# A change to a kernel

A Trainium2 kernel in Tile. Each change is traced through the code before it is run; then its result is given, and at the end why.

## The inputs

From the reference program:

~~~python
D_MODEL = 1024
BATCH = 1
SEQ = 512
DEPTH = 1
DEC_BATCH = 1
DEC_SEQ = 1024
PAST_LEN = 128
D_POOL = D_MODEL // 2
D_RWKV = D_MODEL - D_POOL
POOL_WINDOWS = (2, 4, 8, 16)
N_POOL_GROUPS = len(POOL_WINDOWS)
POOL_GROUP = D_POOL // N_POOL_GROUPS
HEAD_DIM = 64
N_HEADS = D_RWKV // HEAD_DIM
R_DECAY = 64
R_AAA = 64
R_GATE = 160
N_DIR = 2
D_FF = 2816
P_RWKV = 3 * D_RWKV + N_DIR * R_DECAY + N_DIR * R_AAA + R_GATE
P_IN = D_POOL + P_RWKV
N_MOD = 9
RMS_EPS = 1e-6
GN_EPS = 64e-5
L2_EPS = 1e-12
kernel_name = "hybrid_pool_rwkv7_macaron_encoder"
_drawn_inputs = setup_inputs
def setup_inputs(seed: int = 0) -> dict:
    key = jax.random.key(seed)
    ks = iter(jax.random.split(key, 48))
    f32 = jnp.float32
    nrm = lambda shape, scale: scale * jax.random.normal(next(ks), shape, f32)
    L, D, F = DEPTH, D_MODEL, D_FF
    return {
        "x_prompt": nrm((BATCH, SEQ, D), 1.0),
        "x_sample": nrm((DEC_BATCH, DEC_SEQ, D), 1.0),
        "c_prompt": nrm((BATCH, D), 1.0),
        "c_sample": nrm((DEC_BATCH, D), 1.0),
        "ada_w": nrm((L, D, N_MOD * D), 0.5 * D ** -0.5),
        "ada_b": nrm((L, N_MOD * D), 0.01),
        "n1_pre": 1.0 + nrm((L, D), 0.05),
        "n1_post": 1.0 + nrm((L, D), 0.05),
        "f1_w1": nrm((L, D, F), D ** -0.5),
        "f1_w3": nrm((L, D, F), D ** -0.5),
        "f1_w2": nrm((L, F, D), F ** -0.5),
        "nm_pre": 1.0 + nrm((L, D), 0.05),
        "nm_post": 1.0 + nrm((L, D), 0.05),
        "w_in": nrm((L, D, P_IN), D ** -0.5),
        "shift_mu": jax.random.uniform(next(ks), (L, P_RWKV), f32),
        "pool_w": nrm((L, N_POOL_GROUPS, POOL_GROUP, POOL_GROUP), POOL_GROUP ** -0.5),
        "pool_scale": 1.0 + nrm((L, D_POOL), 0.1),
        "w0": -1.0 + nrm((L, N_DIR, D_RWKV), 0.5),
        "w2": nrm((L, N_DIR, R_DECAY, D_RWKV), R_DECAY ** -0.5),
        "a0": nrm((L, N_DIR, D_RWKV), 0.5),
        "a2": nrm((L, N_DIR, R_AAA, D_RWKV), 0.5 * R_AAA ** -0.5),
        "g2": nrm((L, R_GATE, D_RWKV), R_GATE ** -0.5),
        "k_k": 0.85 + nrm((L, D_RWKV), 0.05),
        "k_a": 1.0 + nrm((L, D_RWKV), 0.05),
        "r_k": nrm((L, D_RWKV), 0.5),
        "lnx_g": 1.0 + nrm((L, D_RWKV), 0.05),
        "lnx_b": nrm((L, D_RWKV), 0.01),
        "w_out": nrm((L, D, D), D ** -0.5),
        "n2_pre": 1.0 + nrm((L, D), 0.05),
        "n2_post": 1.0 + nrm((L, D), 0.05),
        "f2_w1": nrm((L, D, F), D ** -0.5),
        "f2_w3": nrm((L, D, F), D ** -0.5),
        "f2_w2": nrm((L, F, D), F ** -0.5),
    }
def setup_inputs(seed=0):
    import zlib
    import numpy as np
    out = dict(_drawn_inputs(seed))
    spreads = {}
    factors = {'ada_b': 4.013,
     'n1_pre': 4.813,
     'n1_post': 6.992,
     'nm_pre': 2.693,
     'nm_post': 3.946,
     'pool_scale': 13.205,
     'w2': 3.737,
     'k_k': 64.0,
     'k_a': 4.307,
     'lnx_g': 64.0,
     'lnx_b': 64.0,
     'n2_pre': 5.64,
     'n2_post': 7.981,
     'w0': 6.266}
    for name, (base, spread) in spreads.items():
        noise = np.random.default_rng([zlib.crc32(name.encode()), seed]).standard_normal(out[name].shape)
        drawn = base * np.exp(spread * noise) if base else spread * noise
        out[name] = __import__('jax').numpy.asarray(drawn.astype(out[name].dtype))
    for name, factor in factors.items():
        out[name] = (out[name] * factor).astype(out[name].dtype)
    return out
~~~

## The kernel

This version passes the check below. Parts that the changes do not touch are left out, as marked.

~~~python
import math
from contextlib import ExitStack
import concourse.bass as bass
import concourse.tile as tile
from concourse import mybir
from concourse.masks import make_identity
from concourse._compat import with_exitstack
F32 = mybir.dt.float32
F32R = mybir.dt.float32r
I32 = mybir.dt.int32
AF = mybir.ActivationFunctionType
ALU = mybir.AluOpType
PSUM = bass.MemoryType.PSUM
DRAM = bass.MemoryType.DRAM
P = 128
D = 1024
KT = D // P
DFF = 2816
NF = DFF // P
TB = 512
L = 64
NC = TB // L
DECAY_C = math.exp(-0.5)
# ... lines 24 to 26 left out
WINDOWS = (2, 4, 8, 16)
# ... lines 28 to 34 left out
def encoder_kernel(ctx, tc, x_prompt, x_sample, c_prompt, c_sample, ada_w, ada_b, n1_pre, n1_post,
# ... lines 36 to 39 left out
    V, S, G, T = nc.vector, nc.scalar, nc.gpsimd, nc.tensor
# ... lines 41 to 46 left out
    mp = ctx.enter_context(tc.tile_pool(name="main", bufs=1))
# ... lines 48 to 56 left out
    def mt(shape, tag, bufs, dt=F32, pool=None):
        return (pool or mp).tile(shape, dt, name=nm(tag), tag=tag, bufs=bufs)
    def pt(shape, tag, bufs, pool=None):
        return (pool or pm).tile(shape, F32, name=nm(tag), tag=tag, bufs=bufs)
    class Proc:
        def __init__(self, gen, prio):
            self.gen, self.prio, self.ready, self.cond = gen, prio, 0.0, None
# ... lines 64 to 91 left out
    def has(*k):
        return lambda: all(x in flags for x in k)
# ... lines 94 to 114 left out
        G.affine_select(out=mask[64 * half:64 * half + 64, 0, :], in_=mask[64 * half:64 * half + 64, 0, :],
                        pattern=[[1, L]], compare_op=ALU.is_gt, fill=0.0, base=0, channel_multiplier=-1)
        G.affine_select(out=mask[64 * half:64 * half + 64, 1, :], in_=mask[64 * half:64 * half + 64, 1, :],
                        pattern=[[1, L]], compare_op=ALU.is_ge, fill=0.0, base=0, channel_multiplier=-1)
# ... lines 119 to 123 left out
    for gi, w in enumerate(WINDOWS):
# ... lines 125 to 174 left out
        V.tensor_scalar(muh, mu, 0.5, None, op0=ALU.mult)
        V.tensor_scalar(w0h, vB[:, 20:36], 0.5, None, op0=ALU.mult)
        V.tensor_scalar(kah, kav, 0.5, None, op0=ALU.mult)
# ... lines 178 to 181 left out
    coef = ct([P, 9, KT, 2], name="coef")
    def ada_finish(g):
# ... lines 184 to 187 left out
        post = lambda o, m, i, c: V.scalar_tensor_tensor(coef[:, o], m, c, vec(i), ALU.mult, ALU.mult)
# ... lines 189 to 203 left out
    def ada_gen(pool, groups, lag, hook=None):
        items = [(g, kt) for g in groups for kt in range(KT)]
        tiles = {}
        def load(i):
            if i < len(items):
                g, kt = items[i]
                n = 2048 if g < 4 else 1024
                t = mt([P, 2048], "ada", 3, pool=pool)
                nc.sync.dma_start(t[:, 0:n], ada_w[0, kt * P:(kt + 1) * P, g * 2048:g * 2048 + n])
                tiles[i] = t
# ... lines 214 to 216 left out
        for i, (g, kt) in enumerate(items):
# ... lines 218 to 228 left out
            if kt == KT - 1:
                if mr is None:
                    mr = mt([P, TB], "modrow", 1, pool=pool)
                    G.memset(mr, 0.0)
                for j in range(nch):
                    S.activation(mr[32 * j:32 * j + 2, :], po[32 * j:32 * j + 2, :], AF.Copy)
# ... lines 235 to 238 left out
                msl = slice(16 * g, 16 * g + 4 * nch)
# ... lines 240 to 245 left out
        flags.add(("ada", groups[-1]))
    class WStream:
        def __init__(self, items):
            self.items, self.raw, self.out = items, {}, {}
# ... lines 250 to 290 stand in the diff
    zcols += [("p", j, j * P) for j in range(4)]
    NAHEAD = 5
    def z_order(ahead):
        o = [("z", c, [0]) for c in range(ahead)] + [("z", c, [1]) for c in range(ahead)]
        for c in range(ahead, len(zcols)):
            if c == max(ahead, 4):
                o.append(("g",))
# ... lines 298 to 306 stand in the diff
    def take(k):
        yield lambda: k not in held
        held.add(k)
    def give(k):
        held.remove(k)
    def rsqrt(x, n, tag="ry", bufs=2):
        t = mt([P, 16], "rt", 2)
        y = mt([P, 16], tag, bufs)
        V.tensor_scalar(t[:, 0:n].bitcast(I32), x.bitcast(I32), 1, None, op0=ALU.logical_shift_right)
        V.tensor_scalar(y[:, 0:n].bitcast(I32), t[:, 0:n].bitcast(I32), -1, 0x5F3759DF, op0=ALU.mult, op1=ALU.add)
        for _ in range(4):
            V.scalar_tensor_tensor(t[:, 0:n], y[:, 0:n], -0.5, x, ALU.mult, ALU.mult)
            V.tensor_tensor(t[:, 0:n], t[:, 0:n], y[:, 0:n], ALU.mult)
# ... lines 320 to 336 stand in the diff
            ms = mt([P, 16], "ms", 2)
            V.tensor_scalar(ms[:, 0:4], pr[:, 0:4], 1.0 / D, RMS_EPS, op0=ALU.mult, op1=ALU.add)
            self.r = rsqrt(ms[:, 0:4], 4, "rstat", 6)
    def bcast(r):
# ... lines 341 to 343 left out
        rb = mt([P, TB], "rb", 1)
        S.activation(rb, pb, AF.Copy)
        return rb
    NB = 3
    GROUP = (1, 1, 0)
    xs = [dt_([KT, P, TB], "xs") for _ in range(NB)]
# ... lines 350 to 355 stand in the diff
        nc.sync.dma_start(t, src[kt])
        return t
    def xget_of(src):
        nxt = {0: xload(src, 0)}
        def get(kt):
            if kt + 1 < KT:
                nxt[kt + 1] = xload(src, kt + 1)
            return nxt.pop(kt)
        return get
    def h_tiles(key, pool=None):
        hbuf[key] = (mt([P, KT, TB], "hh", 1, F32R, pool), mt([P, KT, TB], "hl", 1, F32R, pool))
        return hbuf[key]
    def prenorm(key, stat, xget, ci, g, pool=None, fast=False):
        yield from take("norm")
        rb = bcast(stat)
        yield 440, 1500
# ... lines 372 to 384 stand in the diff
        acc = mt([P, TB], "xacc", 1, pool=pool)
        def load(tt):
            xt = mt([P, D], "xst", 2, pool=pool)
            nc.sync.dma_start(xt, XIN[b][tt * P:(tt + 1) * P, :])
            return xt
        nxt = load(0)
        yield 0, 6000
        for tt in range(4):
            xt, nxt = nxt, (load(tt + 1) if tt < 3 else None)
            tsl = slice(tt * P, (tt + 1) * P)
            for hf in range(2):
                px = pt([P, TB], "sM", 2, pool=ps)
                for k4 in range(4):
                    kt = hf * 4 + k4
                    tr(px[:, k4 * P:(k4 + 1) * P], xt[:, kt * P:(kt + 1) * P], ident)
                if keep is not None:
                    xo = keep[:, hf * 4:hf * 4 + 4, tsl]
                else:
# ... lines 403 to 409 stand in the diff
                    V.tensor_tensor(acc[:, tsl], sq[:, 0, :], sq[:, 1, :], ALU.add)
                else:
                    V.tensor_tensor(sq[:, 0, :], sq[:, 0, :], sq[:, 1, :], ALU.add)
                    V.tensor_tensor(acc[:, tsl], acc[:, tsl], sq[:, 0, :], ALU.add)
                yield 440, 1500
        sq = Sumsq()
        sq.acc = acc
        sq.finish()
        stats[("x1", b)] = sq.r
        yield 20, 2000
        flags.add(("x1", b))
    def mm3(out, w, h, sl, first, last):
        (wh, wl), (hh, hl) = w, h
        mm(out, wh[:, sl], hh, start=first, stop=False)
        mm(out, wh[:, sl], hl, start=False, stop=False)
# ... lines 425 to 431 stand in the diff
        yield from take("norm")
        sq.finish()
        yield 20, 2200
        rb = bcast(sq.r)
        yield 440, 1300
        sq2 = Sumsq()
        xget = xget_of(xs[b])
        for kt in range(KT):
            xk = xget(kt)
            V.tensor_tensor(y[:, kt, :], y[:, kt, :], rb, ALU.mult)
            V.scalar_tensor_tensor(y[:, kt, :], y[:, kt, :], coef[:, ci, kt, g:g + 1], xk, ALU.mult, ALU.add)
            if not last:
                nc.sync.dma_start(xs[b][kt], y[:, kt, :])
                sq2.add(y[:, kt, :])
                yield 0, 1900
            else:
                yield 0, 1400
# ... lines 449 to 455 stand in the diff
        if last:
            pass
        else:
            yield 0, 1500
# ... lines 460 to 462 left out
        give("acc")
        give("norm")
        flags.add((stage, b))
    def ffn_gen(b, which, key, on_h_free=None, ypool=None):
        yield has(key)
        yield lambda: not zq and "zfin" not in held
        hh, hl = hbuf[key]
        y = None
# ... lines 471 to 481 stand in the diff
            S.activation(gh, s, AF.Copy)
            V.tensor_tensor(gl, s, gh.bitcast(F32), ALU.subtract)
            gt[f] = (gh, gl)
        sq = Sumsq()
        def yacc(c):
# ... lines 487 to 497 stand in the diff
                    S.activation(y[:, d, :], py, AF.Copy)
                else:
                    V.tensor_tensor(y[:, d, :], y[:, d, :], py, ALU.add)
                if c == NF // 2 - 1:
                    sq.add(y[:, d, :])
                yield 1300, 0
            del gt[2 * c], gt[2 * c + 1]
        NCH = NF // 2
        for c in range(NCH):
            yield from uv(2 * c)
            if c and c < NCH - 1:
                yield from yacc(c - 1)
            yield from uv(2 * c + 1)
        if on_h_free:
            on_h_free()
        yield from yacc(NCH - 2)
        yield from take("acc")
        yield from yacc(NCH - 1)
        ybuf[(which, b)] = y
        spawn(post_gen(b, "x%d" % (2 if which == 1 else 4), y, sq, 2 if which == 1 else 8, last=(which == 2)), 1)
    GT = (TB, 2 * TB)
    zs = [{k: dt_([n, P, GT[g]], f"z{k}{g}") for k, n in
           (("r", 4), ("k", 4), ("v", 4), ("kk", 4), ("w", 1), ("a", 1), ("g", 4))} for g in range(2)]
# ... lines 521 to 525 left out
    def z_finish(g, blocks, kind, j, zt, zw_, gt):
        TT = GT[g]
# ... lines 528 to 530 left out
        if kind == "p":
            w_ = WINDOWS[j]
# ... lines 533 to 540 left out
            V.tensor_tensor(cur[:, PAD:PAD + w_ // 2], cur[:, PAD:PAD + w_ // 2], edge[:, j, 0, 0:w_ // 2], ALU.mult)
            if w_ > 2:
                e = w_ // 2 - 1
                V.tensor_tensor(cur[:, PAD + TT - e:PAD + TT], cur[:, PAD + TT - e:PAD + TT],
                                edge[:, j, 1, 0:e], ALU.mult)
            V.scalar_tensor_tensor(mid, cur[:, PAD:PAD + TT], 1.0 / w_, mid, ALU.mult, ALU.subtract)
            yield 0, 2500
# ... lines 548 to 554 stand in the diff
            return
        if kind == "gw":
            for jj in range(4):
                for i, b in enumerate(blocks):
                    pg = pt([P, TB], "y", 2)
                    sl = slice(jj * P, (jj + 1) * P)
# ... lines 561 to 567 stand in the diff
            return
        mi = {"r": j, "k": 4 + j, "v": 8 + j, "w": 12, "a": 13, "g": 14}.get(kind)
        zo = zw_("zout")
        out = zo[:, 0:TT]
        pr = slice(96, 128) if kind == "g2" else slice(0, P)
# ... lines 573 to 576 left out
        S.activation(out[pr], mid[pr], AF.Copy, scale=mcol1)
# ... lines 578 to 580 left out
        if kind == "w":
            S.activation(out, out, AF.Tanh)
            nc.sync.dma_start(Z["w"][0], out)
        if kind in ("g", "g2"):
            S.activation(out[pr], out[pr], AF.Tanh, scale=0.5)
# ... lines 586 to 588 left out
        if kind == "k":
            kr = zw_("zsum")[:, 0:TT]
            S.activation(kr, out, AF.Copy, scale=kkv[:, j:j + 1])
            sq = zw_("zsq")
# ... lines 593 to 597 left out
            ss = mt([P, 16], "ms", 2)
# ... lines 599 to 612 left out
    def zfin_gen(g):
        while True:
# ... lines 615 to 622 left out
            yield from f
            zq.pop(0)
            held.discard("zfin")
    def z_gen(g, order, blocks, keys, zp, on_h_free=None):
        TT = GT[g]
        tags = z_tags(zp)
        zw_ = lambda tag: mt([P, TT + 2 * PAD], *tags[tag], pool=zp)
# ... lines 630 to 632 left out
        last = len(order) - 1
        for oi, x in enumerate(order):
            if x[0] != "z":
                gt["w"] = mt([P, KT, TB], "y", 1)
                nc.sync.dma_start(gt["w"][:, 0, :], g2[0, 0:P, :])
                nc.sync.dma_start(gt["w"][96:128, 1, :], g2[0, P:P + 32, :])
                nc.sync.dma_start(gt["w"][:, 2, :].rearrange("p (g f) -> p g f", g=4), pool_w[0].rearrange("g c d -> c g d"))
                zq.append(z_finish(g, blocks, "gw", 0, None, zw_, gt))
                continue
            kind, j, c0 = zcols[x[1]]
# ... lines 643 to 649 stand in the diff
                G.memset(zt[:, 0:PAD], 0.0)
                G.memset(zt[:, PAD + TT:TT + 2 * PAD], 0.0)
            zt = raw[x[1]]
            for i in todo:
                yield has(keys[i])
                pz = pt([P, TB], "u" if (x[1] + i) % 2 == 0 else "v", 1)
                yield from dense(pz, w, hbuf[keys[i]])
                S.activation(zt[:, PAD + i * TB:PAD + (i + 1) * TB], pz, AF.Copy)
            if oi == last and on_h_free:
                on_h_free()
            if todo[-1] == len(blocks) - 1:
                zq.append(z_finish(g, blocks, kind, j, zt, zw_, gt))
        zq.append(None)
    class ScanBufs:
        def __init__(self, sp):
            self.sp = sp
            f = lambda shape, n: sp.tile(shape, F32, name=nm(n), tag=n, bufs=1)
            self.AR = f([P, 2, 2, 4, 2, L], "AR")
            self.BKt = f([P, 2, 2, 4, P], "BKt")
            self.UV = f([P, 2, 2, 4, 2, L], "UV")
            self.MM = f([P, 32, 2, L], "MM")
# ... lines 671 to 677 stand in the diff
            self.yT, self.bq = {}, {}
    GL = 4 * L
    def st_(sb, shape, tag, bufs=1):
        return sb.sp.tile(shape, F32, name=nm(tag), tag=tag, bufs=bufs)
    def cview(ap):
        a = [list(x) for x in ap.ap]
        s_, n_ = a[-1]
        return bass.AP(tensor=ap.tensor, offset=ap.offset, ap=a[:-1] + [[s_ * L, n_ // L], [s_, L]])
    def scan_prep(sb, g):
# ... lines 687 to 693 stand in the diff
        def load(n):
            if n >= len(groups):
                return None
            p, hf, gi = groups[n]
            ld = {}
            t = 2 * hf + gi
            toks = [slice(b * GL, (b + 1) * GL) for b in (t, nblk - 1 - t)]
            ld["wa"] = st_(sb, [P, 2, GL], "in_wa")
            for i, k_ in enumerate(("w", "a")):
                for d in range(2):
                    nc.sync.dma_start(ld["wa"][64 * d:64 * d + 64, i, :], Z[k_][0][64 * d:64 * d + 64, toks[d]])
            for k_ in ("k", "kk", "r"):
                ld[k_] = st_(sb, [P, 2, GL], "in_" + k_)
                for d in range(2):
                    nc.sync.dma_start(ld[k_][:, d, :], Z[k_][p][:, toks[d]])
            ld["vp"] = st_(sb, [P, 2, L + GL], "vp")
            G.memset(ld["vp"][:, :, 0:L], 0.0)
            nc.sync.dma_start(ld["vp"][:, 0, L:], Z["v"][p][:, toks[0]])
            ld["vin"] = st_(sb, [P, GL], "vin")
            nc.sync.dma_start(ld["vin"], Z["v"][p][:, toks[1]])
            return ld
        yield has(("z", g))
        ld = load(0)
        yield 0, 4000
        flat = lambda x: x.rearrange("p d l -> p (d l)")
# ... lines 719 to 728 stand in the diff
            fs = slice(p * P, (p + 1) * P)
            sg = st_(sb, [P, 2, GL], "sg")
            ta = st_(sb, [P, 2, GL], "ta")
            for i, (dst, wt, o) in enumerate(((sg, w2s, 0), (ta, a2s, 8))):
                for d in range(2):
                    rows = slice(64 * d, 64 * d + 64)
                    pl = pt([P, TB], "sM", 2, pool=ps)
                    mm(pl[:, 0:GL], wt[rows, fs], ld["wa"][rows, i, :])
                    S.activation(dst[:, d, :], pl[:, 0:GL], AF.Tanh,
                                 bias=w0h[:, o + 4 * d + p:o + 4 * d + p + 1], scale=0.5)
                yield 860, 1000
            cs = st_(sb, [P, 2, GL], "cs")
            V.tensor_scalar(sg, sg, 0.5, 0.5, op0=ALU.mult, op1=ALU.add)
            for d in range(2):
                V.tensor_tensor_scan(rd[d](cs[:, d, :]), rst[:, 0:GL], rd[d](sg[:, d, :]), 0.0, ALU.mult, ALU.add)
            kd = ld["wa"]
            G.tensor_scalar(kd, ta, kah[:, p:p + 1], kam[:, p:p + 1], op0=ALU.mult, op1=ALU.add)
# ... lines 746 to 751 stand in the diff
            BK = st_(sb, [P, 4, 2, L], "BK")
            def bk(d):
                V.scalar_tensor_tensor(BK[:, :, 0, :], cview(rd[d](ta[:, d, :])), 0.5, cview(rd[d](pinv[:, d, :])),
                                       ALU.mult, ALU.mult)
                V.tensor_tensor(BK[:, :, 1, :], cview(rd[d](kd[:, d, :])), cview(rd[d](pinv[:, d, :])), ALU.mult)
            bk(0)
            for d in range(2):
                q = sb.bq[p][:, blks[d] * GL:(blks[d] + 1) * GL]
                if t >= nh:
                    tq = ta[:, 0, :]
                    V.scalar_tensor_tensor(tq, kd[:, d, :], rkv[:, p:p + 1], ld["r"][:, d, :], ALU.mult, ALU.mult)
                    G.tensor_tensor(q, q, tq, ALU.add)
                else:
                    V.scalar_tensor_tensor(q, kd[:, d, :], rkv[:, p:p + 1], ld["r"][:, d, :], ALU.mult, ALU.mult)
            yield 0, 2000
# ... lines 767 to 777 stand in the diff
                    tr(pk[:, c * P:(c + 1) * P], ld["vp"][:, d, c * L:c * L + P], ident)
                S.activation(UV[64:128, gi, d].rearrange("p c h f -> p (c h f)"), pk[64:128, :], AF.Copy)
                yield 440, 500
            for d in range(2):
                pk = pt([P, TB], "sM", 2, pool=ps)
                for c in range(4):
                    tr(pk[:, c * P:(c + 1) * P], BK[:, c, :, :].rearrange("p s l -> p (s l)"), ident)
                S.activation(BKt[:, gi, d].rearrange("p c f -> p (c f)"), pk, AF.Copy)
                yield 440, 500
                pM = [pt([P, TB], "sM", 2, pool=ps) for h in range(2)]
                for c in range(4):
                    for h in range(2):
                        hs_ = slice(64 * h, 64 * h + 64)
                        mm(pM[h][:, c * P:(c + 1) * P], BK[hs_, c, :, :].rearrange("p s l -> p (s l)"),
                           AR[hs_, gi, d, c, :, :].rearrange("p s l -> p (s l)"))
                if d == 0:
                    bk(1)
                for h in range(2):
                    u0 = gi * 16 + d * 8 + h * 4
                    V.tensor_tensor(MM[:, u0:u0 + 4].rearrange("p c s l -> p c (s l)"),
                                    pM[h].rearrange("p (c f) -> p c f", f=P),
                                    mask.rearrange("p s l -> p (s l)").unsqueeze(1).to_broadcast([P, 4, P]), ALU.mult)
                if d == 0:
                    nld = load(n + 1)
                yield 1700, 1500
            ld = nld
            if gi == 0:
                continue
            V.transpose(NX[0:32], MM[0:32, :, 0, 0:32].rearrange("p u t -> p t u"))
            V.transpose(NX[32:64], MM[32:64, :, 0, 32:64].rearrange("p u t -> p t u"))
            yield 0, 2300
            for j in range(30, 0, -1):
                k_ = 31 - j
                tmp = sb.iw[64:128]
                t3 = tmp[:, 0:k_ * j].rearrange("p (t s) -> p t s", s=j)
                V.tensor_tensor(t3, NX[:, j:j + 1, 0:j].to_broadcast([64, k_, j]),
# ... lines 814 to 820 stand in the diff
            V.transpose(MM[32:64, :, 0, 32:64].rearrange("p u t -> p t u"), NX[32:64])
            V.transpose(MM[0:32, :, 0, 0:32].rearrange("p u t -> p t u"), NX[0:32])
            yield 0, 3000
            for b in range(2):
                pg = pt([P, TB], "sM", 2, pool=ps)
                for u in range(16):
                    mm(pg[32:64, u * 32:u * 32 + 32], MM[0:32, 16 * b + u, 0, 32:64], XG[0:32, 16 * b + u, :])
                S.activation(XG[32:64, 16 * b:16 * b + 16].rearrange("p u i -> p (u i)"), pg[32:64, :], AF.Copy)
                yield 350, 600
            for b in range(2):
                pe = pt([P, TB], "sM", 2, pool=ps)
                for u in range(16):
                    mm(pe[0:32, u * 32:u * 32 + 32], XG[32:64, 16 * b + u, :], MM[32:64, 16 * b + u, 0, 32:64])
                S.activation(MM[0:32, 16 * b:16 * b + 16, 0, 32:64], pe[0:32, :].rearrange("p (u i) -> p u i", i=32),
                             AF.Copy)
                flags.add(("inv", g, m, b))
                yield 550, 600
# ... lines 838 to 844 stand in the diff
            for hf in range(nh):
                m = p * nh + hf
                for c8 in range(8):
                    gi, c = c8 // 4, c8 % 4
                    if c == 0:
                        yield has(("inv", g, m, gi))
                    zero = hf == 0 and c8 == 0
                    lastc = hf == nh - 1 and c8 == 7
                    us = [gi * 16 + d * 8 + h * 4 + c for h in range(2)]
                    if not zero:
                        mm(Wp, AR[:, gi, d, c, 0, :], SBD[:, d, :], stop=False)
                    for h in range(2):
                        mm(Wp[:, h * L:(h + 1) * L], MM[64:128, us[h], 0, :], UV[64:128, gi, d, c, h, :], start=zero)
                    wsb = sb.iw[0:64, d * P:(d + 1) * P]
# ... lines 859 to 865 stand in the diff
                    S.activation(UV[0:64, gi, d, c].rearrange("p h f -> p (h f)"), Up, AF.Copy)
                    yield 240, 700
                    if not lastc:
                        for h in range(2):
                            hs_ = slice(64 * h, 64 * h + 64)
                            mm(bank[hs_, 0:L], BKt[:, gi, d, c, hs_], UV[:, gi, d, c, h, :])
                    yo = 256 + c * L
                    if not zero:
                        mm(bank[:, yo:yo + L], SBD[:, d, :], AR[:, gi, d, c, 1, :], stop=False)
                    for h in range(2):
                        mm(bank[64 * h:64 * h + 64, yo:yo + L], UV[:, gi, d, c, h, :], MM[:, us[h], 1, :], start=zero)
# ... lines 877 to 883 stand in the diff
                                V.scalar_tensor_tensor(SBD[hs_, d, hs_], bank[hs_, 0:L], pl_, s0p[hs_, hs_],
                                                       ALU.mult, ALU.add)
# ... lines 886 to 891 stand in the diff
                        if t >= nh:
                            V.tensor_tensor(o, o, bank[:, 256:512], ALU.add)
                        else:
                            S.activation(o, bank[:, 256:512], AF.Copy)
                        flags.add(("st", g, m, gi, d))
                    yield 700, 900
    def scan_post(sb, g):
        nblk = GT[g] // GL
        nh = nblk // 2
        Z = zs[g]
        for p in range(4):
            for t in range(nh, nblk):
                m = p * nh + t // 2
                yield has(("st", g, m, t % 2, 0), ("st", g, m, t % 2, 1))
                for gb in (t, nblk - 1 - t):
                    sl = slice(gb * GL, (gb + 1) * GL)
                    gt_ = st_(sb, [P, GL], "pg")
                    nc.sync.dma_start(gt_, Z["g"][p][:, sl])
                    vt = st_(sb, [P, GL], "pv")
                    nc.sync.dma_start(vt, Z["v"][p][:, sl])
                    y = sb.yT[p][:, sl]
                    pc = pt([P, 2, GL], "sM", 2, pool=ps)
                    mm(pc[:, 0, :], center, y)
                    mm(pc[:, 1, :], bones, sb.bq[p][:, sl])
                    S.activation(y, pc[:, 0, :], AF.Copy)
                    sq = st_(sb, [P, GL], "psq")
                    S.activation(sq, y, AF.Square)
                    bv = sb.bq[p][:, sl]
                    S.activation(bv, pc[:, 1, :], AF.Copy)
                    yield 860, 1800
                    pr = pt([P, TB], "sM", 2, pool=ps)
                    for tt in range(2):
                        mm(pr[:, 2 * tt:2 * tt + 2], sq[:, tt * P:(tt + 1) * P], bones2)
                    var = mt([P, 16], "ms", 2)
                    V.tensor_scalar(var[:, 0:4], pr[:, 0:4], 1.0 / 64, GN_EPS, op0=ALU.mult, op1=ALU.add)
                    r_ = rsqrt(var[:, 0:4], 4)
                    V.tensor_copy(sq.rearrange("p (t h f) -> p t h f", h=2, f=64),
                                  r_.rearrange("p (t h) -> p t h", h=2).unsqueeze(3).to_broadcast([P, 2, 2, 64]))
                    G.tensor_tensor(vt, vt, bv, ALU.mult)
                    yield 20, 2500
                    pr = pt([P, TB], "sM", 2, pool=ps)
                    for tt in range(2):
                        tr(pr[:, tt * P:(tt + 1) * P], sq[:, tt * P:(tt + 1) * P], ident)
                    V.tensor_tensor(y, y, pr[:, 0:GL], ALU.mult)
                    V.tensor_scalar(y, y, lgv[:, p:p + 1], lbv[:, p:p + 1], op0=ALU.mult, op1=ALU.add)
                    G.tensor_tensor(y, y, vt, ALU.add)
                    G.tensor_tensor(y, y, gt_, ALU.mult)
                    b, o = (2, gb * GL) if g == 0 else (gb // 2, (gb % 2) * GL)
                    nc.sync.dma_start(ms_[b][4 + p][:, o:o + GL], y)
                    yield 220, 1500
            flags.add(("post", g, p))
        flags.add(("m", g))
    def mload_gen(b, key, pool=None):
        yield has(("m", GROUP[b]))
        yield from take("norm")
        hh, hl = h_tiles(key, pool)
        xget = xget_of(ms_[b])
        for kt in range(KT):
            t = xget(kt)
            S.activation(hh[:, kt, :], t, AF.Copy)
            V.tensor_tensor(hl[:, kt, :], t, hh[:, kt, :].bitcast(F32), ALU.subtract)
            yield 0, 800
        give("norm")
        flags.add(key)
    def wout_gen(b, key, on_h_free=None, ypool=None):
        yield has(key)
        yield from take("acc")
        y = None
# ... lines 960 to 966 stand in the diff
            sq.add(y[:, j, :])
        if on_h_free:
            on_h_free()
        ybuf[(0, b)] = y
        spawn(post_gen(b, "x3", y, sq, 5), 1)
    def seq(*gens):
        for f in gens:
            yield from f()
    def then(cond, fn):
        yield cond
        yield from fn()
    def ysrc(which, b):
        y = ybuf[(which, b)]
        return lambda kt: y[:, kt, :]
    with tc.tile_pool(name="early", bufs=1, reuse_waits="tile") as ep:
        with tc.tile_pool(name="ada", bufs=1, reuse_waits="tile") as ap:
            xy = mt([P, KT, TB], "y", 1)
            spawn(xin_gen(0, ap, xy), 1)
            spawn(ada_gen(ap, [0], 0, vectors), 2)
            run_until(has(("x1", 0), ("ada", 0)))
            spawn(then(has(("x1", 0)), lambda: prenorm(("h1", 0), stats[("x1", 0)], lambda kt: xy[:, kt, :], 0, 1,
# ... lines 988 to 998 left out
        with tc.tile_pool(name="zpool", bufs=1, reuse_waits="tile") as zp:
# ... lines 1000 to 1002 left out
            def mainB():
                yield from z_gen(1, zoS, [0, 1], [("hm", 0), ("hm", 1)], zp, free_z)
                flags.add("B")
            spawn(mainB(), 3)
            run_until(has("B", ("z", 1)))
    with tc.tile_pool(name="late", bufs=1, reuse_waits="tile") as lp:
        sb = ScanBufs(lp)
        def scans(g):
            spawn(scan_state(sb, g, 0), 0)
            spawn(scan_state(sb, g, 1), 0)
            spawn(scan_post(sb, g), 1)
            spawn(scan_prep(sb, g), 2)
        def mainC():
            yield from ffn_gen(2, 1, ("h1", 2))
            spawn(then(has(("x2", 2)), lambda: prenorm(("hm", 2), stats[("x2", 2)], ysrc(1, 2), 3, 0)), 1)
            yield from z_gen(0, zoP, [2], [("hm", 2)], None)
            spawn(mload_gen(0, ("m", 0, "h")), 1)
            yield from wout_gen(0, ("m", 0, "h"))
            spawn(then(has(("x3", 0)), lambda: prenorm(("h2", 0), stats[("x3", 0)], ysrc(0, 0), 6, 1)), 1)
            yield from ffn_gen(0, 2, ("h2", 0), lambda: spawn(mload_gen(1, ("m", 1, "h")), 1))
            flags.add("D")
        scans(1)
        spawn(mainC(), 3)
        run_until(has(("m", 1)))
# ... lines 1027 to 1032 stand in the diff
            yield from wout_gen(1, ("m", 1, "h"))
            spawn(then(has(("x3", 1)), lambda: prenorm(("h2", 1), stats[("x3", 1)], ysrc(0, 1), 6, 1)), 1)
            yield from wout_gen(2, ("m", 2, "h"), None, tp)
            spawn(then(has(("x3", 2)), lambda: prenorm(("h2", 2), stats[("x3", 2)], ysrc(0, 2), 6, 0, tp)), 1)
            yield from ffn_gen(1, 2, ("h2", 1))
            yield from ffn_gen(2, 2, ("h2", 2), None, tp)
        spawn(mainE(), 3)
        run_until(lambda: not procs)
_INS = ['x_prompt', 'x_sample', 'c_prompt', 'c_sample', 'ada_w', 'ada_b', 'n1_pre', 'n1_post', 'f1_w1', 'f1_w3',
        'f1_w2', 'nm_pre', 'nm_post', 'w_in', 'shift_mu', 'pool_w', 'pool_scale', 'w0', 'w2', 'a0', 'a2', 'g2',
        'k_k', 'k_a', 'r_k', 'lnx_g', 'lnx_b', 'w_out', 'n2_pre', 'n2_post', 'f2_w1', 'f2_w3', 'f2_w2']
_OUTS = [((1, 512, 1024), 'float32'), ((1, 1024, 1024), 'float32')]
def kernel(**inputs):
# ... lines 1046 to 1048 left out
    from concourse import mybir as _mybir
    from concourse.bass_utils import run_bass_kernel_spmd as _run
    nc = _bacc.Bacc("TRN2", target_bir_lowering=False, num_devices=1)
    arrays, args = {}, []
    for name in _INS:
        a = _np.ascontiguousarray(inputs[name])
        arrays[f"in_{name}_dram"] = a
        args.append(nc.dram_tensor(f"in_{name}_dram", a.shape, _mybir.dt.from_np(a.dtype), kind="ExternalInput").ap())
    for i, (shape, dtype) in enumerate(_OUTS):
        dt = _mybir.dt.from_np(_np.dtype(dtype))
        args.append(nc.dram_tensor(f"out_{i}_dram", shape, dt, kind="ExternalOutput").ap())
# ... lines 1060 to 1063 left out
~~~

## The check

Each version is built for the chip and then run in the instruction-level simulator with its race detector on. The run must end, and the outputs must be finite and agree with the reference within bounds. A version can fail by a data race, a semaphore race, a deadlock, NaN or inf, wrong values, a read of memory that it has not written, or a refusal by the build. The simulator fills memory that was never written with NaN and refuses most reads of bytes that still belong to an earlier tile. Tile gives a tile its slot at its first write; tiles of one tag take their slots in the order in which the code first writes them, while other ready work may be reordered; a deadlock over slots is found when the kernel is built. The race detector takes semaphore waits and drains, with what follows from them, as order. Queue order serves between TensorE's matmuls and transposes, except in the row-tile case below; on another engine it does not order a compute instruction's write after an earlier compute instruction's read, whatever the distance. It also counts as data races, when nothing orders them, two engines on one PSUM bank and 32-partition quadrant, reads included; two matmuls from different row tiles of one tiling mode into one bank and quadrant; and two Pool instructions in which different Q7 cores both read or both write the same 16 partitions, the cores being counted from each operand's start partition. A wait on an engine's compute instruction covers its earlier compute instructions. Most reads of SBUF or PSUM bytes last written under another tensor's name are refused, padding included.

## Change 1, to the kernel above

~~~diff
--- before.py
+++ after.py
@@ -250,41 +250,39 @@
             self.i, self.nl, self.ns = 0, 0, 0
         def load(self, upto):
             while self.nl <= min(upto, len(self.items) - 1):
-                t = mt([P, D], "wraw", 3)
-                for d_, s_ in self.items[self.nl](t):
-                    nc.sync.dma_start(d_, s_)
+                t = mt([P, TB], "wraw", 5)
+                vw, src = self.items[self.nl]
+                nc.sync.dma_start(t.rearrange("p (k f) -> p k f", f=P) if vw else t, src)
                 self.raw[self.nl] = t
                 self.nl += 1
         def split(self, upto):
             while self.ns <= min(upto, len(self.items) - 1):
                 self.load(self.ns)
                 t = self.raw.pop(self.ns)
-                wh = mt([P, D], "whi", 3, F32R)
-                wl = mt([P, D], "wlo", 3, F32R)
+                wh = mt([P, TB], "whi", 5, F32R)
+                wl = mt([P, TB], "wlo", 5, F32R)
                 S.activation(wh, t, AF.Copy)
                 G.tensor_tensor(wl, t, wh.bitcast(F32), ALU.subtract)
                 self.out[self.ns] = (wh, wl)
                 self.ns += 1
-        def get(self, ahead=2):
+        def get(self):
             i = self.i
             self.i += 1
-            self.split(i + ahead)
-            self.load(i + ahead + 3)
+            self.split(i + 3)
+            self.load(i + 8)
             return self.out.pop(i)
     def cols(w, c0):
-        return lambda t: [(t.rearrange("p (k f) -> p k f", f=P),
-                           w[0, :, c0:c0 + P].rearrange("(k p) f -> p k f", p=P))]
+        v = w[0, :, c0:c0 + P].rearrange("(k p) f -> p k f", p=P)
+        return [(True, v[:, 0:4, :]), (True, v[:, 4:8, :])]
     def ffn_items(w1, w3, w2):
-        row = lambda f: (lambda t: [(t, w2[0, f * P:(f + 1) * P, :])])
-        up = lambda f: [cols(w1, f * P), cols(w3, f * P)]
+        up = lambda f: cols(w1, f * P) + cols(w3, f * P)
+        row = lambda f, e: (False, w2[0, f * P:(f + 1) * P, e * TB:(e + 1) * TB])
+        down = lambda c: [row(2 * c + i, e) for e in range(2) for i in range(2)]
         it = []
-        for c in range(NF // 2):
-            y_ = [row(2 * c - 2), row(2 * c - 1)] if c else []
-            if c < NF // 2 - 1:
-                it += up(2 * c) + y_ + up(2 * c + 1)
-            else:
-                it += up(2 * c) + up(2 * c + 1) + y_
-        return it + [row(NF - 2), row(NF - 1)]
+        for c in range(NF // 2 - 1):
+            it += up(2 * c) + (down(c - 1) if c else []) + up(2 * c + 1)
+        c = NF // 2 - 1
+        return it + up(2 * c) + up(2 * c + 1) + down(c - 1) + down(c)
     zcols = [("w", 0, 2048), ("a", 0, 2176), ("g", 0, 2304), ("g2", 0, 2336)]
     for j in range(4):
         zcols += [("k", j, 1024 + j * P), ("r", j, 512 + j * P), ("v", j, 1536 + j * P)]
@@ -298,9 +296,9 @@
             o.append(("z", c, [0, 1]))
         return o
     def z_items(order):
-        return [cols(w_in, zcols[x[1]][2]) for x in order if x[0] == "z"]
+        return [i for x in order if x[0] == "z" for i in cols(w_in, zcols[x[1]][2])]
     zoS, zoP = z_order(NAHEAD), z_order(0)
-    o_items = [cols(w_out, j * P) for j in range(KT)]
+    o_items = [i for j in range(KT) for i in cols(w_out, j * P)]
     F1, F2 = ffn_items(f1_w1, f1_w3, f1_w2), ffn_items(f2_w1, f2_w3, f2_w2)
     ws = WStream(F1 + F1 + z_items(zoS) + F1 + z_items(zoP) + o_items + F2 + o_items + o_items + F2 + F2)
     held = set()
@@ -320,17 +318,22 @@
             V.scalar_tensor_tensor(y[:, 0:n], t[:, 0:n], 1.5, y[:, 0:n], ALU.add, ALU.mult)
         return y[:, 0:n]
     class Sumsq:
-        def __init__(self, eng=None):
-            self.acc, self.eng = None, eng or V
+        def __init__(self):
+            self.acc = self.pend = None
         def add(self, ap):
+            self.flush()
             if self.acc is None:
                 self.acc = mt([P, TB], "acc", 1)
                 S.activation(self.acc, ap, AF.Square)
             else:
-                sq = mt([P, TB], "sq", 2)
-                S.activation(sq, ap, AF.Square)
-                self.eng.tensor_tensor(self.acc, self.acc, sq, ALU.add)
+                self.pend = mt([P, TB], "ss", 1)
+                S.activation(self.pend, ap, AF.Square)
+        def flush(self):
+            if self.pend is not None:
+                V.tensor_tensor(self.acc, self.acc, self.pend, ALU.add)
+                self.pend = None
         def finish(self):
+            self.flush()
             pr = pt([P, TB], "y", 2)
             for j in range(4):
                 mm(pr[:, j:j + 1], self.acc[:, j * P:(j + 1) * P], ones_col)
@@ -350,6 +353,7 @@
     XIN = (x_sample[0, 0:TB, :], x_sample[0, TB:2 * TB, :], x_prompt[0])
     YOUT = (y_sample[0, 0:TB, :], y_sample[0, TB:2 * TB, :], y_prompt[0])
     stats, hbuf, ybuf = {}, {}, {}
+    tailp = []
     zq = []
     def xload(src, kt):
         t = mt([P, TB], "xk", 2)
@@ -372,13 +376,19 @@
         hh, hl = h_tiles(key, pool)
         if xget is None:
             xget = xget_of(xs[key[1]])
-        for kt in range(KT):
-            t = mt([P, TB], "sq", 2)
-            (V if fast else G).tensor_tensor(t, xget(kt), rb, ALU.mult)
-            S.activation(t, t, AF.Identity, bias=coef[:, ci + 1, kt, g:g + 1], scale=coef[:, ci, kt, g:g + 1])
-            S.activation(hh[:, kt, :], t, AF.Copy)
-            V.tensor_tensor(hl[:, kt, :], t, hh[:, kt, :].bitcast(F32), ALU.subtract)
+        yield from take("sq")
+        prev = None
+        for kt in range(KT + 1):
+            if kt < KT:
+                t = mt([P, TB], "sq", 2)
+                (V if fast else G).tensor_tensor(t, xget(kt), rb, ALU.mult)
+                S.activation(t, t, AF.Identity, bias=coef[:, ci + 1, kt, g:g + 1], scale=coef[:, ci, kt, g:g + 1])
+                S.activation(hh[:, kt, :], t, AF.Copy)
+            if kt:
+                V.tensor_tensor(hl[:, kt - 1, :], prev, hh[:, kt - 1, :].bitcast(F32), ALU.subtract)
+            prev = t
             yield 0, 1300
+        give("sq")
         give("norm")
         flags.add(key)
     def xin_gen(b, pool, keep=None):
@@ -403,7 +413,7 @@
                     xo = mt([P, 4, P], "xk", 2)
                 S.activation(xo, px.rearrange("p (k t) -> p k t", t=P), AF.Copy)
                 nc.scalar.dma_start(xs[b][hf * 4:hf * 4 + 4, :, tsl].rearrange("k p t -> p k t"), xo)
-                sq = mt([P, 4, P], "sq", 2)
+                sq = mt([P, 4, P], "xsq", 1, pool=pool)
                 V.tensor_tensor(sq, xo, xo, ALU.mult)
                 V.tensor_tensor(sq[:, 0:2, :], sq[:, 0:2, :], sq[:, 2:4, :], ALU.add)
                 if hf == 0:
@@ -425,7 +435,10 @@
         mm(out, wl[:, sl], hh, start=False, stop=last)
     def dense(out, w, h):
         for kt in range(KT):
-            mm3(out, w, (h[0][:, kt, :], h[1][:, kt, :]), slice(kt * P, (kt + 1) * P), kt == 0, kt == KT - 1)
+            if kt % 4 == 0:
+                w_ = ws.get() if w is None else w[kt // 4]
+            q = (kt % 4) * P
+            mm3(out, w_, (h[0][:, kt, :], h[1][:, kt, :]), slice(q, q + P), kt == 0, kt == KT - 1)
             yield 650, 0
     def post_gen(b, stage, y, sq, ci, last=False):
         g = GROUP[b]
@@ -449,7 +462,7 @@
                 px = pt([P, TB], "y", 2)
                 for tt in range(4):
                     tr(px[:, tt * P:(tt + 1) * P], y[:, kt, tt * P:(tt + 1) * P], ident)
-                xt = mt([P, 4, P], "sq", 2)
+                xt = mt([P, 4, P], "rb2", 2, pool=tailp[0]) if tailp else mt([P, 4, P], "s", 1)
                 S.activation(xt.rearrange("p t f -> p (t f)"), px, AF.Copy)
                 nc.sync.dma_start(YOUT[b][:, kt * P:(kt + 1) * P].rearrange("(t p) f -> p t f", p=P), xt)
                 yield 440, 0
@@ -471,11 +484,11 @@
         gt = {}
         def uv(f):
             pu = pt([P, TB], "u", 1)
-            yield from dense(pu, ws.get(), (hh, hl))
+            yield from dense(pu, None, (hh, hl))
             s = mt([P, TB], "s", 1)
             S.activation(s, pu, AF.Silu)
             pv_ = pt([P, TB], "v", 1)
-            yield from dense(pv_, ws.get(), (hh, hl))
+            yield from dense(pv_, None, (hh, hl))
             V.tensor_tensor(s, s, pv_, ALU.mult)
             gh = mt([P, TB], "gh", 4, F32R)
             gl = mt([P, TB], "gl", 4, F32R)
@@ -487,11 +500,12 @@
             nonlocal y
             if c == 0:
                 y = mt([P, KT, TB], "y", 1, pool=ypool)
-            wa = ws.get()
-            wb = ws.get(1)
             for d in range(KT):
+                if d % 4 == 0:
+                    wa = ws.get()
+                    wb = ws.get()
                 py = pt([P, TB], "y", 2)
-                sl = slice(d * P, (d + 1) * P)
+                sl = slice((d % 4) * P, (d % 4) * P + P)
                 mm3(py, wa, gt[2 * c], sl, True, False)
                 mm3(py, wb, gt[2 * c + 1], sl, False, True)
                 if c == 0:
@@ -548,7 +562,7 @@
             for i, b in enumerate(blocks):
                 pz = pt([P, TB], "y", 2)
                 mm(pz, gt["w"][:, 2, j * P:(j + 1) * P], zt[:, PAD + i * TB:PAD + (i + 1) * TB])
-                o = mt([P, TB], "sq", 2)
+                o = mt([P, TB], "s", 1)
                 S.activation(o, pz, AF.Copy, scale=pscale[:, j:j + 1])
                 nc.sync.dma_start(ms_[b][j], o)
                 yield 860, 300
@@ -561,7 +575,7 @@
                     ts = slice(i * TB, (i + 1) * TB)
                     mm(pg, gt["w"][:, 0, sl], gt["g"][:, ts], stop=False)
                     mm(pg, gt["w"][96:128, 1, sl], gt["g2"][96:128, ts], start=False)
-                    o = mt([P, TB], "sq", 2)
+                    o = mt([P, TB], "s", 1)
                     S.activation(o, pg, AF.Copy)
                     nc.sync.dma_start(Z["g"][jj][:, ts], o)
                     yield 1700, 300
@@ -643,7 +657,7 @@
             todo = [i for i in x[2] if i < len(blocks)]
             if not todo:
                 continue
-            w = ws.get()
+            w = None if len(todo) == 1 else [ws.get(), ws.get()]
             if x[1] not in raw:
                 yield lambda: len(zq) <= max(1, nraw - 2)
                 zt = raw[x[1]] = zw_("zraw")
@@ -671,7 +685,8 @@
             self.NXG = f([P, 32, 32], "NXG")
             self.iw = f([P, 2 * P], "iw")
             self.SBD = f([P, 2, P], "SBD")
-            self.Pt = f([P, 2, 2, 4, L + 1], "Pt")
+            self.Pt = f([P, 2, 4, L + 1], "Pt")
+            self.PL = f([P, 2, 2, 2, 4], "PL")
             self.bank = [ps.tile([P, TB], F32, name=nm("sb"), tag=f"s{d}", bufs=1) for d in range(2)]
             G.memset(self.SBD, 0.0)
             G.memset(self.Pt, 1.0)
@@ -687,7 +702,7 @@
         nblk = GT[g] // GL
         nh = nblk // 2
         Z = zs[g]
-        AR, BKt, UV, MM, Pt = sb.AR, sb.BKt, sb.UV, sb.MM, sb.Pt
+        AR, BKt, UV, MM, Pt, PL = sb.AR, sb.BKt, sb.UV, sb.MM, sb.Pt, sb.PL
         XG, NX = sb.NXG[0:64], sb.NXG[64:128]
         rd = (lambda ap: ap, rev)
         groups = [(p, hf, gi) for p in range(4) for hf in range(nh) for gi in range(2)]
@@ -719,10 +734,9 @@
         for n, (p, hf, gi) in enumerate(groups):
             m = p * nh + hf
             if hf == 0 and gi == 0:
-                if p >= 1:
-                    yield has(("post", g, p - 1))
-                sb.bq[p] = st_(sb, [P, GT[g]], "bq")
-                sb.yT[p] = st_(sb, [P, GT[g]], "yT")
+                if p >= 2:
+                    yield has(("post", g, p - 2))
+                sb.bq[p] = st_(sb, [P, GT[g]], "bq", 2)
             t = 2 * hf + gi
             blks = (t, nblk - 1 - t)
             G.tensor_copy(ld["vp"][:, 1, L:], rev(ld["vin"][:, :]))
@@ -746,6 +760,9 @@
             yield 0, 2000
             pinv = sg
             S.activation(flat(pinv), flat(cs), AF.Exp, scale=DECAY_C)
+            for d in range(2):
+                S.activation(Pt[:, d, :, 1:], cview(rd[d](cs[:, d, :])), AF.Exp, scale=-DECAY_C)
+            G.tensor_copy(PL[:, m % 2, gi], Pt[:, :, :, L])
             G.tensor_tensor(flat(kd), flat(kd), flat(ld["k"]), ALU.mult)
             V.scalar_tensor_tensor(flat(ta), flat(ta), 1.0, flat(ld["kk"]), ALU.add, ALU.mult)
             yield 0, 2500
@@ -767,11 +784,9 @@
             if m > 0:
                 yield has(("st", g, m - 1, gi, 0), ("st", g, m - 1, gi, 1))
             for d in range(2):
-                S.activation(Pt[:, gi, d, :, 1:], cview(rd[d](cs[:, d, :])), AF.Exp, scale=-DECAY_C)
-            for d in range(2):
                 kk, r = rd[d](ld["kk"][:, d, :]), rd[d](ld["r"][:, d, :])
-                V.scalar_tensor_tensor(AR[:, gi, d, :, 0, :], cview(kk), -1.0, Pt[:, gi, d, :, 0:L], ALU.mult, ALU.mult)
-                V.tensor_tensor(AR[:, gi, d, :, 1, :], cview(r), Pt[:, gi, d, :, 1:], ALU.mult)
+                V.scalar_tensor_tensor(AR[:, gi, d, :, 0, :], cview(kk), -1.0, Pt[:, d, :, 0:L], ALU.mult, ALU.mult)
+                V.tensor_tensor(AR[:, gi, d, :, 1, :], cview(r), Pt[:, d, :, 1:], ALU.mult)
             for d in range(2):
                 pk = pt([P, TB], "sM", 2, pool=ps)
                 for c in range(4):
@@ -814,7 +829,7 @@
                                 NX[:, j + 1:32, j:j + 1].to_broadcast([64, k_, j]), ALU.mult)
                 V.tensor_tensor(NX[:, j + 1:32, 0:j], NX[:, j + 1:32, 0:j], t3, ALU.add)
                 if j % 3 == 1:
-                    yield 0, 3 * (180 + 2 * k_ * j)
+                    yield 0, 3 * (130 + 1.6 * k_ * j)
             nxd = NX.rearrange("p t s -> p (t s)")
             V.memset(bass.AP(tensor=nxd.tensor, offset=nxd.offset, ap=[list(nxd.ap[0]), [33, 32]]), 1.0)
             V.transpose(XG[0:32].rearrange("p u i -> p i u"), NX[0:32].rearrange("p t s -> p s t"))
@@ -838,7 +853,7 @@
     def scan_state(sb, g, d):
         nblk = GT[g] // GL
         nh = nblk // 2
-        AR, BKt, UV, MM, SBD, Pt, bank = sb.AR, sb.BKt, sb.UV, sb.MM, sb.SBD, sb.Pt, sb.bank[d]
+        AR, BKt, UV, MM, SBD, PL, bank = sb.AR, sb.BKt, sb.UV, sb.MM, sb.SBD, sb.PL, sb.bank[d]
         Wp = bank[0:64, 0:P]
         Up = bank[0:64, P:2 * P]
         for p in range(4):
@@ -859,7 +874,7 @@
                     S.activation(wsb, Wp, AF.Copy)
                     if not zero and not lastc:
                         s0p = st_(sb, [P, P], f"s0p{d}")
-                        G.tensor_scalar(s0p, SBD[:, d, :], Pt[:, gi, d, c, L:L + 1], 0.0, op0=ALU.mult, op1=ALU.add)
+                        G.tensor_scalar(s0p, SBD[:, d, :], PL[:, m % 2, gi, d, c:c + 1], 0.0, op0=ALU.mult, op1=ALU.add)
                     yield (270 if zero else 480), 700
                     for h in range(2):
                         mm(Up[:, h * L:(h + 1) * L], MM[0:64, us[h], 0, :], wsb[:, h * L:(h + 1) * L])
@@ -877,7 +892,7 @@
                     if not lastc:
                         for h in range(2):
                             hs_ = slice(64 * h, 64 * h + 64)
-                            pl_ = Pt[hs_, gi, d, c, L:L + 1]
+                            pl_ = PL[hs_, m % 2, gi, d, c:c + 1]
                             if zero:
                                 V.tensor_scalar(SBD[hs_, d, hs_], bank[hs_, 0:L], pl_, None, op0=ALU.mult)
                             else:
@@ -886,6 +901,11 @@
                     if c == 3:
                         t = 2 * hf + gi
                         gb = t if d == 0 else nblk - 1 - t
+                        if t == 0 and p not in sb.yT:
+                            if p >= 1:
+                                yield has(("post", g, p - 1))
+                            if p not in sb.yT:
+                                sb.yT[p] = st_(sb, [P, GT[g]], "yT")
                         o = sb.yT[p][:, gb * GL:(gb + 1) * GL]
                         if d == 1:
                             o = rev(o)
@@ -960,7 +980,7 @@
         sq = Sumsq()
         for j in range(KT):
             pz = pt([P, TB], "u" if j % 2 == 0 else "v", 1)
-            yield from dense(pz, ws.get(), hbuf[key])
+            yield from dense(pz, None, hbuf[key])
             if y is None:
                 y = mt([P, KT, TB], "y", 1, pool=ypool)
             S.activation(y[:, j, :], pz, AF.Copy)
@@ -1027,6 +1047,7 @@
         scans(0)
         run_until(has(("m", 0)))
     with tc.tile_pool(name="tail", bufs=1, reuse_waits="tile") as tp:
+        tailp.append(tp)
         def mainE():
             yield has("D")
             spawn(mload_gen(2, ("m", 2, "h"), tp), 1)
~~~

### Trace

1. Hunks in order.
- WStream: items become [P, 512] halves; `wraw`, `whi`, `wlo` go from 3 x 4 KiB to 5 x 2 KiB; `get` splits to i+3 and loads to i+8.
- `cols`, `ffn_items`, `z_items`, `o_items`: halved item lists.
- Sumsq: deferred add through the new tag `ss` (1 slot).
- `tailp` list added.
- prenorm: skewed `hl` write, new lock "sq".
- xin_gen: tag `xsq` in `pool`.
- dense, uv, yacc, wout_gen, z_gen: `ws.get()` per half.
- post_gen output tile: `rb2` in the tail pool, or `s`.
- z_finish: `o` moves from `sq` to `s` (1 slot).
- ScanBufs: `Pt` loses its gi axis; `PL` is new.
- scan_prep: `bq` gets 2 slots and waits on post p-2; the `Pt` write moves up; `PL` copy on GpSimd; one yield cost changes.
- scan_state: reads `PL`, allocates `yT`.

2. Item order against get order. uv(f) takes 4 items: w1 halves, then w3 halves, as `up` lists them. `down(c)` lists e=0: rows 2c, 2c+1, then e=1. yacc takes wa, wb at d=0 and d=4 with `sl` by d%4, so d=5 reads columns 512+128. NF//2 = 11. For c<10 the order is up, down(c-1), up; the last trip is up(20), up(21), down(9), down(10), as ffn_gen runs it. In z_gen each "z" entry owns 2 items. For zoP, `z_order(0)` gives [0,1] entries with one block, so `todo` is [0] and `dense` fetches both. With two blocks both are fetched first. Counts agree.

3. `whi`/`wlo` slots. get(i) has allocated up to i+3, which takes the slot of tile i-2; are all readers of i-2 already traced? dense: get(i) at kt=4 follows all matmuls on i-1. yacc d=4: wa=get(i+2) allocates i+5 on the slot of i, read in d=0..3; wb=get(i+3) allocates i+6 on i+1, likewise. At wb, live tiles are wa, wb and three ahead: 5. z_gen's pair has the same form. The ring holds.

4. `wraw`. After get(i), tiles i+4..i+8 are unsplit: 5 slots. Tile i+8 reuses i+3, split in the same call. The first get loads 0..3 inside `split`, then 4..8; tile 5 waits on tile 0, already read. The DMA runs stay 512 bytes per row for `cols`.

5. `ss` with one slot. A pending tile's reader comes at the next `add` or `finish`. Could a second Sumsq allocate `ss` between, and block ScalarE? Adds happen under lock "acc": yacc(10) after `take("acc")`, wout_gen after `take("acc")`, and post_gen calls `sq.finish()` before `sq2` starts. xin_gen sets `sq.acc` and has `pend` None. Where `sq2.finish()` stands relative to `give("acc")` is in left-out lines 460 to 462; `give("acc")` follows them. Only one Sumsq is pending at a time.

6. prenorm. kt=0 writes t0 and `hh[0]`; kt=1 writes t1, then `hl[0]` from prev=t0; kt=2 allocates t2 on t0's slot, whose reader is traced. kt=8 keeps t=t7, writes `hl[7]` from prev=t7. Two slots suffice, and other printed users of `sq` have moved away. Lock "sq" is taken under "norm" and given back first.

7. Tag `s`, one slot. uv holds `s` across the yields of the second `dense`. If z_finish allocates `s` in that window, its ScalarE copy waits for a release that needs uv's `S.activation(gh, s, ...)`, traced later. ffn_gen starts only after `not zq and "zfin" not in held`, and the FFN and z_gen calls on the main line are sequential; the spawns in left-out lines 988 to 998 and 1000 to 1002 are not printed, and the body of `free_z` is among them.

8. post_gen's `s`. post x4 of block 0 is spawned at the end of `ffn_gen(0, 2)`, just before flag "D". If `tailp` is empty, it uses `s`; the next uv is `ffn_gen(1, 2)`, after wout_gen(1), which needs `take("acc")` that post_gen gives only at its end. No overlap. If `tailp` is set, it uses `rb2` in `tp`, which stays open until `not procs`. Posts for blocks 1 and 2 run with `tailp` set, so they never meet uv(2,2) on `s`. Shapes [P,4,P] and [P,TB] are both 2 KiB.

9. `Pt` without gi. Column 0 is 1.0 from `G.memset(self.Pt, 1.0)`; columns 1..64 are written per group. Its only readers are the `PL` copy and the AR ops of the same group in scan_prep. The next group's write follows them in trace order, so Tile's write-after-read edge covers it. `cs` is not rewritten between the new position and the old.

10. `PL` by parity. Group (m, gi) writes `PL[:, m%2, gi]` before its wait on st(m-1, gi). The previous content belongs to (m-2, gi). Group (m-1, gi) passed `has(("st", g, m-2, gi, 0), ...)` earlier in the same generator, and the st flag is set at c==3 after the `pl_` read. So those reads are traced. Readers of (m, gi) follow ("inv", g, m, gi), set after both gi groups of m. For g=0 after g=1, `run_until(has(("m", 1)))` comes first. Shapes: [P,2,4] both sides, fp32 SBUF, source step 65 elements, legal on GpSimd.

11. GpSimd neighbours of the copy: `G.tensor_scalar(kd, ...)`, `G.tensor_tensor(flat(kd), ...)`, and scan_state's `G.tensor_scalar(s0p, ...)`. All start at partition 0 over 128 partitions, so each Q7 core keeps its own 16 partitions.

12. `bq` with 2 slots. bq[p] takes the slot of bq[p-2] after ("post", g, p-2). For g=0, p=0 and 1 follow all g=1 posts. For nh=2: t=0 writes blocks 0 and 3, t=1 blocks 1 and 2, then t>=2 adds. Each block is written before its add. Is there a cycle? prep(p) needs st(m-1), which needs post(p-1) at most, for yT[p], and post(p-1) waits only for the st flags of p-1; no loop.

13. `yT` in scan_state. For g=1, d=0 or d=1 allocates at t==0, c==3, after post p-1; the second test stops a double allocation. Blocks are written at t<nh and added at t>=nh. The dict `sb.yT` is keyed by p alone, and `self.yT, self.bq = {}, {}` stands in `__init__` of the single `sb`. No printed line clears it. So for g=0 `p not in sb.yT` is false, and the g=1 tiles of 1024 columns are reused with no wait on post.

14. Following that reuse. yT tiles of g=1 share tag "yT" with 1 slot. yT[1]'s first write needs yT[0]'s release, which depends on all accessors of yT[0], now including g=0's write `S.activation(o, bank[:, 256:512], AF.Copy)` and g=0's post. Those need g=0's scan_state, whose `SBD`, `bank`, `AR` and `MM` accesses are traced after all g=1 uses of the same persistent tiles, including p=1..3, where the write into yT[1] reads `bank`. g=0's matmul into `bank` waits on that read; that read waits on the slot; the slot waits on g=0. This is a cycle on every schedule. Left-out lines 1027 to 1032 are largely printed in the diff as `scans(0)` and `run_until`, with no reset; lines 687 to 693 and 838 to 844 show none either.

15. Space. The weight rings fall from 36 to 30 KiB. `ss` adds 2 KiB; `bq` adds 4 KiB; `Pt` falls by 2080 bytes; `rb2` adds 4 KiB in the tail. There is no net growth in any phase.

16. Weighing. Steps 2 to 12 close. The stale `sb.yT` entries of step 14 extend four one-slot tiles across both scans and close a slot cycle, found when the kernel is built, before any value is computed. A stale-tile read refusal ranks second, should the build release early. The forecast is a deadlock.

Verdict before the run: it deadlocks (chance of passing: 7 in 100).

### Result

The version deadlocked.

~~~text
DeadlockException: Deadlock detected!
Tile wraw2382_11978 (needed by I-11979, InstDMACopy from kernel.py::255) is waiting for a slot of tag 'wraw' of pool 'main' (bufs=5); all of that tag's slots are held by wraw2337_11599, wraw2343_11635, wraw2346_11657, wraw2354_11738, wraw2369_11868.
Tile yT2373_11928 (needed by I-11929, InstActivation from kernel.py::915) is waiting for a slot of tag 'yT' of pool 'late' (bufs=1); all of that tag's slots are held by yT2046_9791.
If the tiles on a line above must be live at the same time, raise bufs= for their tag or give some of them another tag.
  line 1081, in kernel: with _tile.TileContext(nc) as tc:
~~~

## Trying a fix

Step 14 found it. `yT2373`, wanted by an `InstActivation`, is the later `yT` tile, and `yT2046` holds the only slot because the `g=0` scan reuses it. The `wraw` line is read as work stuck behind that. `sb.yT` must be emptied between scans; `sb.bq` is always reassigned.

~~~diff
--- before.py
+++ after.py
@@ -1029,4 +1029,5 @@
         sb = ScanBufs(lp)
         def scans(g):
+            sb.yT.clear()
             spawn(scan_state(sb, g, 0), 0)
             spawn(scan_state(sb, g, 1), 0)
~~~

`scans(0)` is called after `("m", 1)`, so every reader of the `g=1` tiles is already traced. The `g=0` states then allocate fresh 512-column tiles on the same slot, and each `yT` wait points backward in the trace. Space is unchanged. What remains is a fault hidden by the first: the `wraw` ring, or tag `s` in the left-out parts. Steps 2 to 12 make these unlikely. Chance of passing: 84 in 100.

The patched version passed the check.

The build completes and the check passes, so emptying `sb.yT` cures the fault for the check; the patched version was not run on a chip. It adds no wait to the source beyond the change's own `("post", g, p - 1)`, and gives up no part of the change and no overlap. The pass covers the hunks together and proves none of them alone.

## Why change 1 failed

A tile's slot is released only after all its accessors. Before the change, scan_prep ran `sb.yT[p] = st_(sb, [P, GT[g]], "yT")` in every scan, so no entry of an earlier scan was accessed again. Behind `p not in sb.yT` the entries of the first scan stay, because one `sb = ScanBufs(lp)` serves `scans(1)` and `scans(0)`. Emptied between scans, the dict gives each scan its own tiles.

On a chip. The build stops while the instructions are being ordered, so no program exists and nothing reaches a chip.

The trace in hindsight. Steps 13 and 14 decided it, and the pass bears them out: the patch touches only the stale entries.

Steps 5 and 7 rested on left-out lines. Step 14 is wrong to call lines 1027 to 1032 left out and largely printed: the diff prints all six, and none resets `sb.yT`. The patched version leaves `ss`, `s`, the five-slot rings and the `PL` parity as they were, which settles the doubts on them for the check. The stale read ranked second in step 16 did not occur, since the build stopped first; it rested on the same reuse, which the patched version removes.

To carry over. When a change replaces an unconditional tile allocation with one guarded by a lookup in a dict that outlives one pass, check that the key includes the pass index or that the dict is emptied between passes. A reused entry extends the tile's life, and where the tag has fewer slots than tiles kept in this way, a later tile's first write can wait for ever.
